# A change to a kernel

A Trainium2 kernel in Tile. Each change is traced through the code before it is run; then its result is given, and at the end why.

## The inputs

From the reference program:

~~~python
D_MODEL = 2048
BATCH = 1
SEQ = 256
DEPTH = 2
CHUNK = 64
N_META = 16
N_A_LAYERS = DEPTH // 2
N_B_LAYERS = DEPTH - N_A_LAYERS
SSD_EXPAND = 2
SSD_D_INNER = SSD_EXPAND * D_MODEL
SSD_HEADDIM = 64
SSD_HEADS = SSD_D_INNER // SSD_HEADDIM
SSD_GROUPS = 8
SSD_HEADS_PER_GROUP = SSD_HEADS // SSD_GROUPS
SSD_STATE = 128
SSD_CONV = 4
SSD_CONV_DIM = SSD_D_INNER + 2 * SSD_GROUPS * SSD_STATE
SSD_IN_DIM = SSD_D_INNER + SSD_CONV_DIM + SSD_HEADS
SB_HEAD_DIM = 128
SB_HEADS = D_MODEL // SB_HEAD_DIM
SB_WIDTH = SB_HEADS * SB_HEAD_DIM
Q_BLOCK = 128
FFN_HIDDEN = -(-8 * D_MODEL // (3 * 256)) * 256
EPS = 1e-6
kernel_name = "yoco_ssd_stickbreaking_hybrid"
_drawn_inputs = setup_inputs
def setup_inputs(seed: int = 0) -> dict:
    key = jax.random.key(seed)
    ks = jax.random.split(key, 24)
    f32 = jnp.float32
    def nrm(k, shape, scale):
        return jax.random.normal(k, shape, f32) * scale
    x = nrm(ks[0], (BATCH, SEQ, D_MODEL), 1.0)
    meta_tokens = nrm(ks[1], (N_META, D_MODEL), 1.0)
    norm_mix = 1.0 + nrm(ks[2], (DEPTH, D_MODEL), 0.02)
    norm_ffn = 1.0 + nrm(ks[3], (DEPTH, D_MODEL), 0.02)
    ssd_in_proj = nrm(ks[4], (N_A_LAYERS, D_MODEL, SSD_IN_DIM), D_MODEL ** -0.5)
    ssd_conv_w = nrm(ks[5], (N_A_LAYERS, SSD_CONV, SSD_CONV_DIM), SSD_CONV ** -0.5)
    ssd_conv_b = nrm(ks[6], (N_A_LAYERS, SSD_CONV_DIM), 0.02)
    dt0 = jnp.exp(jax.random.uniform(ks[7], (N_A_LAYERS, SSD_HEADS), f32,
                                     math.log(1e-3), math.log(1e-1)))
    ssd_dt_bias = dt0 + jnp.log(-jnp.expm1(-dt0))
    ssd_a_log = jnp.log(jax.random.uniform(ks[8], (N_A_LAYERS, SSD_HEADS), f32, 1.0, 16.0))
    ssd_d = 1.0 + nrm(ks[9], (N_A_LAYERS, SSD_HEADS), 0.02)
    ssd_norm = 1.0 + nrm(ks[10], (N_A_LAYERS, SSD_D_INNER), 0.02)
    ssd_out_proj = nrm(ks[11], (N_A_LAYERS, SSD_D_INNER, D_MODEL), SSD_D_INNER ** -0.5)
    kv_norm = 1.0 + nrm(ks[12], (D_MODEL,), 0.02)
    w_kv = nrm(ks[13], (D_MODEL, 2 * SB_WIDTH), D_MODEL ** -0.5)
    sb_w_q = nrm(ks[14], (N_B_LAYERS, D_MODEL, SB_WIDTH), D_MODEL ** -0.5)
    sb_w_o = nrm(ks[15], (N_B_LAYERS, SB_WIDTH, D_MODEL), SB_WIDTH ** -0.5)
    ffn_gate_up = nrm(ks[16], (DEPTH, D_MODEL, 2 * FFN_HIDDEN), D_MODEL ** -0.5)
    ffn_down = nrm(ks[17], (DEPTH, FFN_HIDDEN, D_MODEL), FFN_HIDDEN ** -0.5)
    final_norm = 1.0 + nrm(ks[18], (D_MODEL,), 0.02)
    return {"x": x, "meta_tokens": meta_tokens, "norm_mix": norm_mix, "norm_ffn": norm_ffn,
            "ssd_in_proj": ssd_in_proj, "ssd_conv_w": ssd_conv_w, "ssd_conv_b": ssd_conv_b,
            "ssd_dt_bias": ssd_dt_bias, "ssd_a_log": ssd_a_log, "ssd_d": ssd_d,
            "ssd_norm": ssd_norm, "ssd_out_proj": ssd_out_proj, "kv_norm": kv_norm,
            "w_kv": w_kv, "sb_w_q": sb_w_q, "sb_w_o": sb_w_o, "ffn_gate_up": ffn_gate_up,
            "ffn_down": ffn_down, "final_norm": final_norm}
def setup_inputs(seed=0):
    import zlib
    import numpy as np
    out = dict(_drawn_inputs(seed))
    spreads = {}
    factors = {'norm_ffn': 3.654,
     'ssd_d': 4.469,
     'ssd_norm': 3.376,
     'kv_norm': 19.421,
     'final_norm': 8.083}
    for name, (base, spread) in spreads.items():
        noise = np.random.default_rng([zlib.crc32(name.encode()), seed]).standard_normal(out[name].shape)
        drawn = base * np.exp(spread * noise) if base else spread * noise
        out[name] = __import__('jax').numpy.asarray(drawn.astype(out[name].dtype))
    for name, factor in factors.items():
        out[name] = (out[name] * factor).astype(out[name].dtype)
    return out
~~~

## The kernel

This version passes the check below. Lines that stand in the diff are not repeated here, as marked.

~~~python
from contextlib import ExitStack
import concourse.bass as bass
import concourse.tile as tile
from concourse import mybir
F32 = mybir.dt.float32
F32R = mybir.dt.float32r
AF = mybir.ActivationFunctionType
ALU = mybir.AluOpType
PSUM = bass.MemoryType.PSUM
DRAM = bass.MemoryType.DRAM
P = 128
D = 2048
KD = D // P
SEQ = 256
META = 16
T = SEQ + META
G = 8
HPG = 8
HD = 64
NH = G * HPG
DI = 4096
GT = DI // G // P
FF = 5632
KF = FF // P
CONV = 4
EPS = 1e-6
WC = 8
BLK = [(0, 128), (128, 256), (256, 272)]
OQ = 128
SCALE = 128 ** -0.5
NEG = -1e30
FILLERS = 4
def trunk(tc, a, out):
    nc = tc.nc
    V, S, PE = nc.vector, nc.scalar, nc.tensor
    with tc.tile_pool(name="const", bufs=1) as cp, \
            tc.tile_pool(name="up", bufs=1) as upool, \
# ... lines 38 to 49 stand in the diff
        nc.scalar.dma_start(gd, a["gd"])
        hd = cp.tile([NH, 2], F32, name="hd")
        nc.scalar.dma_start(hd, a["hd"])
        ones = cp.tile([P, P], F32, name="ones")
        V.memset(ones, 1.0)
        epst = cp.tile([P, 1], F32, name="epst")
        V.memset(epst, EPS)
        ident = cp.tile([P, P], F32, name="ident")
        nc.gpsimd.memset(ident, 0.0)
        nc.gpsimd.affine_select(out=ident, in_=ident, compare_op=ALU.not_equal, fill=1.0,
                                base=0, pattern=[[-1, P]], channel_multiplier=1)
        causal = cp.tile([P, P], F32, name="causal")
        nc.gpsimd.memset(causal, 1.0)
        nc.gpsimd.affine_select(out=causal, in_=causal, compare_op=ALU.is_ge, fill=0.0,
                                base=0, pattern=[[1, P]], channel_multiplier=-1)
        sel = cp.tile([P, P], F32, name="sel")
        nc.gpsimd.memset(sel, 1.0)
        nc.gpsimd.affine_select(out=sel, in_=sel, compare_op=ALU.is_ge, fill=0.0,
                                base=-(P - 1), pattern=[[0, P]], channel_multiplier=1)
        uid = [0]
        def nm(s):
            uid[0] += 1
            return f"{s}_{uid[0]}"
# ... lines 73 to 78 stand in the diff
            V.tensor_tensor(out=lo[:, :n, :m], in0=raw[:, :n, :m],
                            in1=hi[:, :n, :m].bitcast(F32), op=ALU.subtract)
            return hi, lo
        def mac(ps, hi, lo, j, xs, k, first, last, m=P):
            xh, xl = xs(k)
            PE.matmul(ps, hi[:, j, :m], xh, start=first, stop=False)
            PE.matmul(ps, hi[:, j, :m], xl, start=False, stop=False)
            PE.matmul(ps, lo[:, j, :m], xh, start=False, stop=last)
        def project(src, K, xs, n, m=P):
            ps = pp.tile([P, 512], F32, tag="pp", name=nm("pp"))
            o = ps[:m, :n]
            for k0 in range(0, K, WC):
                c = min(WC, K - k0)
                hi, lo = weights(src, k0, c, m)
# ... lines 93 to 99 stand in the diff
                for i, src in enumerate(srcs):
                    if k0 == 0:
                        pss.append(pp.tile([P, 512], F32, tag="pp", name=nm("pp")))
# ... lines 103 to 108 stand in the diff
            V.scalar_tensor_tensor(out=dst[:, 1, k, :], in0=src, scalar=gcol,
                                   in1=dst[:, 0, k, :].bitcast(F32),
                                   op0=ALU.mult, op1=ALU.subtract)
        def sumsq(acc, src, first):
            n = src.shape[-1]
            if first:
                S.activation(acc, src, AF.Square)
            else:
                sq = sp.tile([P, T], F32, tag="sq", name=nm("sq"))
                S.activation(sq[:, :n], src, AF.Square)
# ... lines 119 to 144 stand in the diff
            wT = q0.tile([P, 3, NH], F32, name="wT")
            ybuf = {}
            with tc.tile_pool(name="dtp", bufs=1) as dq:
                psd = project(a["w_dt"], KD, xs0, T, NH)
                v = dq.tile([NH, T], F32, name="v")
                V.tensor_tensor(out=v, in0=psd, in1=rB[:NH], op=ALU.mult)
                V.tensor_scalar(v, v, hd[:, 0:1], None, ALU.add)
                e = dq.tile([NH, T], F32, name="e")
                S.activation(e, v, AF.Abs)
                S.activation(e, e, AF.Exp, scale=-1.0)
                den = dq.tile([NH, T], F32, name="den")
                V.tensor_scalar(den, e, 2.0, None, ALU.add)
                V.reciprocal(den, den)
                V.tensor_tensor(out=e, in0=e, in1=den, op=ALU.mult)
                s2 = dq.tile([NH, T], F32, name="s2")
                V.tensor_tensor(out=s2, in0=e, in1=e, op=ALU.mult)
                V.tensor_scalar(den, s2, 1.0 / 17.0, None, ALU.mult)
                for c in (15, 13, 11, 9, 7, 5, 3):
                    V.scalar_tensor_tensor(out=den, in0=den, scalar=1.0 / c, in1=s2,
                                           op0=ALU.add, op1=ALU.mult)
                V.scalar_tensor_tensor(out=den, in0=den, scalar=1.0, in1=e,
                                       op0=ALU.add, op1=ALU.mult)
                V.tensor_scalar(v, v, 0.0, None, ALU.max)
                dt = dq.tile([NH, T], F32, name="dt")
                V.scalar_tensor_tensor(out=dt, in0=den, scalar=2.0, in1=v,
                                       op0=ALU.mult, op1=ALU.add)
                na = dq.tile([NH, 1], F32, name="na")
                S.activation(na, hd[:, 1:2], AF.Exp)
                da = dq.tile([NH, T], F32, name="da")
                V.tensor_scalar(da, dt, na, -1.0, ALU.mult, ALU.mult)
                cum = dq.tile([NH, T], F32, name="cum")
                for b0, b1 in BLK:
                    V.tensor_tensor_scan(cum[:, b0:b1], ones[:NH, :b1 - b0], da[:, b0:b1],
                                         0.0, ALU.mult, ALU.add)
                nc.sync.dma_start(cumD, cum)
                pt = ptp.tile([P, 512], F32, tag="pt", name=nm("pt"))
                for b, (b0, b1) in enumerate(BLK):
                    n = b1 - b0
                    PE.transpose(pt[:n, b * NH:(b + 1) * NH], cum[:, b0:b1], ident[:NH, :NH])
                    PE.transpose(pt[:n, (3 + b) * NH:(4 + b) * NH], dt[:, b0:b1], ident[:NH, :NH])
                for b, (b0, b1) in enumerate(BLK):
# ... lines 186 to 192 stand in the diff
                V.tensor_tensor(out=wT[:, 0:2, :], in0=lst, in1=cumT[:, 0:2, :], op=ALU.subtract)
                S.activation(wT[:, 0:2, :], wT[:, 0:2, :], AF.Exp)
                V.tensor_tensor(out=wT[:, 0:2, :], in0=wT[:, 0:2, :], in1=dtT[:, 0:2, :], op=ALU.mult)
                S.activation(lst[:, 1, :], lst[:, 1, :], AF.Exp)
# ... lines 197 to 213 stand in the diff
                for i in range(1, CONV):
                    V.scalar_tensor_tensor(out=ca, in0=xi[:, i:i + T], scalar=cw[:, i, ct:ct + 1],
# ... lines 216 to 242 stand in the diff
                V.tensor_tensor(out=cb[:16, 416:432], in0=pc[:16, 416:432], in1=causal[:16, :16], op=ALU.mult)
# ... lines 244 to 297 stand in the diff
                    V.scalar_tensor_tensor(out=yt, in0=xc[:, j, :], scalar=gd[:, 0, c:c + 1], in1=py[:, :T],
                                           op0=ALU.mult, op1=ALU.add)
# ... lines 300 to 307 stand in the diff
                    V.scalar_tensor_tensor(out=zs[:, j, :], in0=zs[:, j, :], scalar=gd[:, 1, c:c + 1], in1=rg,
                                           op0=ALU.mult, op1=ALU.mult)
                    S.copy(yb[:, 0, j, :], zs[:, j, :])
                    V.tensor_tensor(out=yb[:, 1, j, :], in0=zs[:, j, :], in1=yb[:, 0, j, :].bitcast(F32),
                                    op=ALU.subtract)
                ybuf[g] = yb
            def out_project(g0, u_next):
                last = u_next is not None
                def xs(k):
                    t = ybuf[g0 + k // GT]
                    return t[:, 0, k % GT, :], t[:, 1, k % GT, :]
                def finish(m, ps):
                    V.tensor_tensor(out=h[:, m, :], in0=ps, in1=h[:, m, :], op=ALU.add)
                    if last:
                        split_scaled(u_next, m, h[:, m, :], gam[:, 2, m:m + 1])
                        sumsq(acc, h[:, m, :], m == 0)
# ... lines 324 to 341 stand in the diff
                    tc.tile_pool(name=f"fft{layer}", bufs=2) as ft:
                hid = fp.tile([P, 2, KF, n], F32R, name=f"hid{layer}")
# ... lines 344 to 355 stand in the diff
                    S.copy(hid[:, 0, m, :], ut)
                    V.tensor_tensor(out=hid[:, 1, m, :], in0=ut, in1=hid[:, 0, m, :].bitcast(F32),
                                    op=ALU.subtract)
                hx = hilo(hid)
                nb = FILLERS
                for i, ps in enumerate(project_block([dn[m] for m in range(nb)], KF, hx, n)):
                    finish(i, ps)
                for m in range(nb, KD):
                    finish(m, project(dn[m], KF, hx, n))
        ukv = [None]
        def finish0(m, ps):
            if m == 0:
                ukv[0] = upool.tile([P, 2, KD, T], F32R, tag="u", name="ukv")
            V.tensor_tensor(out=h[:, m, :], in0=ps, in1=h[:, m, :], op=ALU.add)
            split_scaled(ukv[0], m, h[:, m, :], gam[:, 4, m:m + 1])
# ... lines 371 to 380 stand in the diff
            ob = b1p.tile([P, 2, KD, SEQ], F32R, name="ob")
            L0, L1 = META + 128, T
            W = L0 + L1
            mask = b1p.tile([P, W], F32, name="mask")
            nc.gpsimd.memset(mask, 0.0)
            for c0, c1, base in ((0, L0, META), (L0, W, META + 128)):
                nc.gpsimd.affine_select(out=mask[:, c0:c1], in_=mask[:, c0:c1], compare_op=ALU.is_gt,
                                        fill=NEG, base=base, pattern=[[-1, c1 - c0]], channel_multiplier=1)
            reset = b1p.tile([P, W], F32, name="reset")
            nc.gpsimd.memset(reset, 0.0)
# ... lines 391 to 397 stand in the diff
                V.tensor_tensor(out=sc, in0=psc[:, :W], in1=mask, op=ALU.add)
                kp = b2p.tile([P, W], F32, tag="kp", name=nm("kp"))
                S.activation(kp, sc, AF.Sigmoid, scale=-SCALE)
                S.activation(sc, sc, AF.Sigmoid, scale=SCALE)
                tl = b2p.tile([P, W], F32, tag="tl", name=nm("tl"))
                n = W - 1
# ... lines 404 to 411 stand in the diff
                PE.transpose(pb[:, 128:256], sc[:, L0 + META:L0 + META + 128], ident)
                PE.transpose(pb[:, 256:384], sc[:, L0 + META + 128:W], ident)
                aa = b2p.tile([META, SEQ], F32, tag="aa", name=nm("aa"))
# ... lines 415 to 421 stand in the diff
                S.copy(ob[:, 0, m, :], po[:, :SEQ])
# ... lines 423 to 439 stand in the diff
                va = b2p.tile([META, P], F32, tag="va", name=nm("va"))
                vb = b2p.tile([P, 2, P], F32, tag="vb", name=nm("vb"))
                S.copy(va, pt[:META, 0:128])
                S.copy(vb, pt[:, 128:384].rearrange("p (b d) -> p b d", b=2))
                attend(m, kT, qT, va, vb)
            u = upool.tile([P, 2, KD, T], F32R, tag="u", name="u2")
            def finish_o(m, ps):
                hm = h[:, m, META:]
                V.tensor_tensor(out=hm, in0=ps, in1=hm, op=ALU.add)
                g1 = gam[:, 3, m:m + 1]
                S.activation(u[:, 0, m, META:], hm, AF.Identity, scale=g1)
                V.scalar_tensor_tensor(out=u[:, 1, m, META:], in0=hm, scalar=g1,
                                       in1=u[:, 0, m, META:].bitcast(F32), op0=ALU.mult, op1=ALU.subtract)
                sumsq(acc[:, META:], hm, m == 0)
            xo = hilo(ob)
            for i, ps in enumerate(project_block([a["w_o"][m] for m in range(FILLERS)], KD, xo, SEQ)):
# ... lines 456 to 474 stand in the diff
def columns(np, v):
    return v.reshape(-1, P).T
def arrange(inputs):
    import numpy as np
    i = {n: np.asarray(v) for n, v in inputs.items()}
    hT = np.concatenate([i["meta_tokens"], i["x"][0]], axis=0).T
    w_in = i["ssd_in_proj"][0]
    main = 2 * DI + 2 * G * P
    gammas = [i["norm_mix"][0], i["norm_mix"][1], i["norm_ffn"][0], i["norm_ffn"][1],
              i["kv_norm"], i["final_norm"]]
    conv = [i["ssd_conv_w"][0][t] for t in range(CONV)] + [i["ssd_conv_b"][0]]
    arrays = {
        "hT": hT.reshape(KD, P, T).transpose(1, 0, 2),
        "gam": np.stack([columns(np, g) for g in gammas], axis=1),
        "conv": np.stack([columns(np, c) for c in conv], axis=1),
        "gd": np.stack([columns(np, np.repeat(i["ssd_d"][0], HD)), columns(np, i["ssd_norm"][0])], axis=1),
        "hd": np.stack([i["ssd_dt_bias"][0], i["ssd_a_log"][0]], axis=1),
        "w_dt": w_in[:, main:].reshape(KD, P, NH).transpose(1, 0, 2),
        "w_in": tiled(np, w_in[:, :main]),
        "w_out": tiled(np, i["ssd_out_proj"][0]),
        "w_kv": tiled(np, i["w_kv"]),
        "w_q": tiled(np, i["sb_w_q"][0]),
        "w_o": tiled(np, i["sb_w_o"][0]),
        "w_gu": np.stack([tiled(np, i["ffn_gate_up"][l]) for l in range(2)]),
        "w_down": np.stack([tiled(np, i["ffn_down"][l]) for l in range(2)]),
    }
    return {n: np.ascontiguousarray(v) for n, v in arrays.items()}
def build(shapes):
    import concourse.bacc as bacc
    nc = bacc.Bacc("TRN2", target_bir_lowering=False, num_devices=1, dynamic_dma_scratch_size=1024)
    a = {n: nc.dram_tensor(n, s, F32, kind="ExternalInput").ap() for n, s in shapes.items()}
    out = nc.dram_tensor("out", (P, KD, SEQ), F32, kind="ExternalOutput").ap()
    with tile.TileContext(nc) as tc:
        trunk(tc, a, out)
    return nc
def kernel(**inputs):
    import numpy as np
    from concourse.bass_utils import run_bass_kernel_spmd
    arrays = arrange(inputs)
    nc = build({n: v.shape for n, v in arrays.items()})
    r = run_bass_kernel_spmd(nc, [arrays], core_ids=[0])
    got = r.results[0]["out"]
    return np.ascontiguousarray(got.transpose(1, 0, 2).reshape(D, SEQ).T)[None]
~~~

## The check

Each version is built for the chip and then run in the instruction-level simulator with its race detector on. The run must end, and the outputs must be finite and agree with the reference within bounds. A version can fail by a data race, a semaphore race, a deadlock, NaN or inf, wrong values, a read of memory that it has not written, or a refusal by the build. The simulator fills memory that was never written with NaN and refuses most reads of bytes that still belong to an earlier tile. Tile gives a tile its slot at its first write; tiles of one tag take their slots in the order in which the code first writes them, while other ready work may be reordered; a deadlock over slots is found when the kernel is built. The race detector takes semaphore waits and drains, with what follows from them, as order. Queue order serves between TensorE's matmuls and transposes, except in the row-tile case below; on another engine it does not order a compute instruction's write after an earlier compute instruction's read, whatever the distance. It also counts as data races, when nothing orders them, two engines on one PSUM bank and 32-partition quadrant, reads included; two matmuls from different row tiles of one tiling mode into one bank and quadrant; and two Pool instructions in which different Q7 cores both read or both write the same 16 partitions, the cores being counted from each operand's start partition. A wait on an engine's compute instruction covers its earlier compute instructions. Most reads of SBUF or PSUM bytes last written under another tensor's name are refused, padding included.

## Change 1, to the kernel above

~~~diff
--- before.py
+++ after.py
@@ -38,12 +38,11 @@
             tc.tile_pool(name="wt", bufs=1) as wp, \
             tc.tile_pool(name="st", bufs=2) as sp, \
             tc.tile_pool(name="dram", bufs=1, space=DRAM) as dp, \
-            tc.tile_pool(name="pp", bufs=4, space=PSUM) as pp:
+            tc.tile_pool(name="pp", bufs=4, space=PSUM) as pp, \
+            tc.tile_pool(name="pr", bufs=1, space=PSUM) as prp:
         h = cp.tile([P, KD, T], F32, name="h")
         gam = cp.tile([P, 6, KD], F32, name="gam")
-        nc.sync.dma_start(gam, a["gam"])
-        for q in range(4):
-            nc.sync.dma_start(h[:, 4 * q:4 * q + 4, :], a["hT"][:, 4 * q:4 * q + 4, :])
+        nc.scalar.dma_start(gam, a["gam"])
         cw = cp.tile([P, CONV + 1, 48], F32, name="cw")
         nc.scalar.dma_start(cw, a["conv"])
         gd = cp.tile([P, 2, 32], F32, name="gd")
@@ -73,6 +72,8 @@
         def weights(src, k0, n, m=P):
             raw = wp.tile([P, WC, P], F32, tag="raw", name=nm("raw"), bufs=5)
             nc.sync.dma_start(raw[:, :n, :m], src[:, k0:k0 + n, :])
+            return halves(raw, n, m)
+        def halves(raw, n, m=P):
             hi = wp.tile([P, WC, P], F32R, tag="hi", name=nm("hi"), bufs=5)
             S.copy(hi[:, :n, :m], raw[:, :n, :m])
             lo = wp.tile([P, WC, P], F32R, tag="lo", name=nm("lo"), bufs=4)
@@ -93,7 +94,7 @@
                 for j in range(c):
                     mac(o, hi, lo, j, xs, k0 + j, k0 + j == 0, k0 + j == K - 1, m)
             return o
-        def project_block(srcs, K, xs, n):
+        def project_block(srcs, K, xs, n, then=None):
             pss = []
             for k0 in range(0, K, WC):
                 c = min(WC, K - k0)
@@ -103,6 +104,8 @@
                     hi, lo = weights(src, k0, c)
                     for j in range(c):
                         mac(pss[i][:, :n], hi, lo, j, xs, k0 + j, k0 + j == 0, k0 + j == K - 1)
+                if k0 == 0 and then:
+                    then()
             return [p[:, :n] for p in pss]
         def split_scaled(dst, k, src, gcol):
             S.activation(dst[:, 0, k, :], src, AF.Identity, scale=gcol)
@@ -119,26 +122,49 @@
                 V.tensor_tensor(out=acc, in0=acc, in1=sq[:, :n], op=ALU.add)
         def rstd(dst, acc, width):
             n = acc.shape[-1]
-            ps = pp.tile([P, 512], F32, tag="pp", name=nm("pp"))
+            ps = prp.tile([P, 512], F32, tag="pr", name=nm("pr"))
             PE.matmul(ps[:, :n], ones, acc, start=True, stop=True)
-            sd = sp.tile([P, T], F32, tag="sd", name=nm("sd"))
-            S.activation(sd[:, :n], ps[:, :n], AF.Sqrt, bias=epst, scale=1.0 / width)
-            V.reciprocal(dst, sd[:, :n])
+            ms = sp.tile([P, T], F32, tag="ms", name=nm("ms"), bufs=1)[:, :n]
+            S.activation(ms, ps[:, :n], AF.Identity, bias=epst, scale=1.0 / width)
+            r0 = sp.tile([P, T], F32, tag="r0", name=nm("r0"), bufs=1)[:, :n]
+            S.activation(r0, ms, AF.Ln)
+            S.activation(r0, r0, AF.Exp, scale=-0.5)
+            r2 = sp.tile([P, T], F32, tag="sq", name=nm("r2"))[:, :n]
+            S.activation(r2, r0, AF.Square)
+            V.scalar_tensor_tensor(out=r2, in0=r2, scalar=-0.5, in1=ms, op0=ALU.mult, op1=ALU.mult)
+            V.scalar_tensor_tensor(out=dst, in0=r2, scalar=1.5, in1=r0, op0=ALU.add, op1=ALU.mult)
         rB = cp.tile([P, T], F32, name="rB")
         acc = cp.tile([P, T], F32, name="acc")
         def hilo(t, c0=0):
             return lambda k: (t[:, 0, k, c0:], t[:, 1, k, c0:])
         u = upool.tile([P, 2, KD, T], F32R, tag="u", name="u0")
-        for k in range(KD):
-            split_scaled(u, k, h[:, k, :], gam[:, 0, k:k + 1])
-            sumsq(acc, h[:, k, :], k == 0)
+        xs0 = hilo(u)
+        first = [pp.tile([P, 512], F32, tag="pp", name=nm("pp"))[:, :T] for _ in range(GT)]
+        for k in range(0, KD, 2):
+            nc.sync.dma_start(h[:, k:k + 2, :], a["hT"][:, k:k + 2, :])
+            raw = wp.tile([P, WC, P], F32, tag="raw", name=nm("raw"), bufs=5)
+            r4 = raw.rearrange("p (m k) c -> p m k c", m=GT)
+            nc.sync.dma_start(r4, a["w_in"][32:32 + GT, :, k:k + 2, :].rearrange("m p k c -> p m k c"))
+            for i in range(2):
+                split_scaled(u, k + i, h[:, k + i, :], gam[:, 0, k + i:k + i + 1])
+            hi, lo = halves(raw, WC)
+            for m in range(GT):
+                for i in range(2):
+                    mac(first[m], hi, lo, 2 * m + i, xs0, k + i, k + i == 0, k + i == KD - 1)
+            for i in range(2):
+                sumsq(acc, h[:, k + i, :], k + i == 0)
         rstd(rB, acc, D)
         with tc.tile_pool(name="ssd0", bufs=1) as q0, \
                 tc.tile_pool(name="ptr", bufs=1, space=PSUM) as ptp, \
-                tc.tile_pool(name="pcb", bufs=1, space=PSUM) as pcp, \
                 tc.tile_pool(name="py", bufs=2, space=PSUM) as pyp, \
                 ExitStack() as ctx:
-            xs0 = hilo(u)
+            xins = []
+            for i in range(4):
+                xi = q0.tile([P, T + CONV - 1], F32, name=f"xin{i}")
+                V.memset(xi[:, :CONV - 1], 0.0)
+                xins.append(xi)
+            for j in range(GT):
+                V.tensor_tensor(out=xins[j][:, CONV - 1:], in0=first[j], in1=rB, op=ALU.mult)
             cumD = dp.tile([NH, T], F32, name="cumD")
             cumT = q0.tile([P, 3, NH], F32, name="cumT")
             dtT = q0.tile([P, 3, NH], F32, name="dtT")
@@ -186,7 +212,7 @@
                     n = b1 - b0
                     V.tensor_copy(cumT[:n, b, :], pt[:n, b * NH:(b + 1) * NH])
                     V.tensor_copy(dtT[:n, b, :], pt[:n, (3 + b) * NH:(4 + b) * NH])
-                pl = pcp.tile([P, 512], F32, tag="pc", name=nm("pl"))
+                pl = pyp.tile([P, 512], F32, tag="py", name=nm("pl"))
                 PE.matmul(pl[:, :2 * NH], sel, cumT[:, 0:2, :], start=True, stop=True)
                 lst = dq.tile([P, 2, NH], F32, name="lst")
                 V.tensor_copy(lst, pl[:, :2 * NH].rearrange("p (b h) -> p b h", b=2))
@@ -197,17 +223,19 @@
                 V.tensor_tensor(out=wT[:, 2, :], in0=wT[:, 0, :], in1=lst[:, 1, :], op=ALU.mult)
             q1 = ctx.enter_context(tc.tile_pool(name="ssd1", bufs=1))
             q2 = ctx.enter_context(tc.tile_pool(name="ssd2", bufs=2))
-            xins = []
-            for i in range(3):
-                xi = q1.tile([P, T + CONV - 1], F32, name=f"xin{i}")
-                V.memset(xi[:, :CONV - 1], 0.0)
-                xins.append(xi)
             cnt = [0]
+            side = []
+            def pump(steps=1):
+                while side and steps:
+                    if next(side[0], True):
+                        side.pop(0)
+                    steps -= 1
             def conv_tile(ct, dst):
-                ps = project(a["w_in"][32 + ct], KD, xs0, T)
-                xi = xins[cnt[0] % 3]
+                xi = xins[cnt[0] % 4]
                 cnt[0] += 1
-                V.tensor_tensor(out=xi[:, CONV - 1:], in0=ps, in1=rB, op=ALU.mult)
+                if cnt[0] > GT:
+                    ps = project(a["w_in"][32 + ct], KD, xs0, T)
+                    V.tensor_tensor(out=xi[:, CONV - 1:], in0=ps, in1=rB, op=ALU.mult)
                 ca = q2.tile([P, T], F32, tag="ca", name=nm("ca"))
                 S.activation(ca, xi[:, 0:T], AF.Identity, scale=cw[:, 0, ct:ct + 1],
                              bias=cw[:, CONV, ct:ct + 1])
@@ -216,27 +244,71 @@
                                            in1=ca, op0=ALU.mult, op1=ALU.add)
                 S.activation(dst, ca, AF.Silu)
             def ssd_project(g):
+                xc = q2.tile([P, GT, T], F32, tag="xc", name=nm("xc"))
+                if g == 0:
+                    for j in range(GT):
+                        conv_tile(j, xc[:, j, :])
                 bc = q2.tile([P, 2, T], F32, tag="bc", name=nm("bc"))
                 conv_tile(32 + g, bc[:, 0, :])
+                pump()
                 conv_tile(40 + g, bc[:, 1, :])
-                xc = q2.tile([P, GT, T], F32, tag="xc", name=nm("xc"))
-                for j in range(GT):
-                    conv_tile(GT * g + j, xc[:, j, :])
+                pump()
+                if g > 0:
+                    for j in range(GT):
+                        conv_tile(GT * g + j, xc[:, j, :])
+                        pump()
                 zs = q2.tile([P, GT, T], F32, tag="zs", name=nm("zs"))
                 for j in range(GT):
                     ps = project(a["w_in"][GT * g + j], KD, xs0, T)
                     zt = q2.tile([P, T], F32, tag="zt", name=nm("zt"))
                     V.tensor_tensor(out=zt, in0=ps, in1=rB, op=ALU.mult)
                     S.activation(zs[:, j, :], zt, AF.Silu)
-                return bc, xc, zs
+                    pump()
+                side.append(ssd_scan(g, bc, xc, zs))
             def head_bcast(t, n, b, g):
                 return t[:n, b, HPG * g:HPG * (g + 1)].unsqueeze(2).to_broadcast([n, HPG, HD])
             def ssd_scan(g, bc, xc, zs):
                 gh = slice(HPG * g, HPG * (g + 1))
-                pc = pcp.tile([P, 512], F32, tag="pc", name=nm("pc"))
+                xd, xw, gm = [None] * 3, [None] * 3, [None] * 3
+                def transposed(b):
+                    b0, b1 = BLK[b]
+                    n = b1 - b0
+                    pt = ptp.tile([P, 512], F32, tag="pt", name=nm("pt"))
+                    for j in range(GT):
+                        PE.transpose(pt[:n, j * P:(j + 1) * P], xc[:, j, b0:b1], ident)
+                    return pt[:n].rearrange("p (h d) -> p h d", d=HD)
+                def scaled(ph, t, b, n, tag):
+                    x = q1.tile([P, HPG, HD], F32, tag=tag, name=nm("x"))
+                    V.tensor_tensor(out=x[:n], in0=ph, in1=head_bcast(t, n, b, g), op=ALU.mult)
+                    return x
+                def load_decay(b):
+                    b0, b1 = BLK[b]
+                    n = b1 - b0
+                    et = q2.tile([P, HPG, n], F32, tag=f"et{b // 2}", name=nm("et"), bufs=3 - b // 2)
+                    nc.sync.dma_start(et[:n], cumD[gh, b0:b1].partition_broadcast(n))
+                    gm[b] = et
+                def decay(b):
+                    n = BLK[b][1] - BLK[b][0]
+                    et = gm[b]
+                    for i in range(HPG):
+                        c = HPG * g + i
+                        S.activation(et[:n, i, :], et[:n, i, :], AF.Relu, scale=-1.0, bias=cumT[:n, b, c:c + 1])
+                    S.activation(et[:n], et[:n], AF.Exp, scale=-1.0)
+                def mix(b):
+                    n = BLK[b][1] - BLK[b][0]
+                    V.tensor_tensor(out=gm[b][:n], in0=gm[b][:n],
+                                    in1=cbd[b].unsqueeze(1).to_broadcast([n, HPG, n]), op=ALU.mult)
+                for b in range(3):
+                    load_decay(b)
+                ef = q2.tile([P, GT, T - OQ], F32, tag="ef", name=nm("ef"))
+                cv = cumD[gh, OQ:].rearrange("(j i) q -> i j q", i=2)
+                for i in range(2):
+                    nc.sync.dma_start(ef[i * HD:(i + 1) * HD], cv[i].partition_broadcast(HD))
+                pc = pyp.tile([P, 512], F32, tag="py", name=nm("pc"))
                 PE.matmul(pc[:, 0:272], bc[:, 0, 0:128], bc[:, 1, :], start=True, stop=True)
                 PE.matmul(pc[:, 272:416], bc[:, 0, 128:256], bc[:, 1, 128:], start=True, stop=True)
                 PE.matmul(pc[:16, 416:432], bc[:, 0, 256:], bc[:, 1, 256:], start=True, stop=True)
+                ph = transposed(0)
                 cb = q2.tile([P, 432], F32, tag="cb", name=nm("cb"))
                 V.tensor_tensor(out=cb[:, 0:128], in0=pc[:, 0:128], in1=causal, op=ALU.mult)
                 V.tensor_tensor(out=cb[:, 272:400], in0=pc[:, 272:400], in1=causal, op=ALU.mult)
@@ -244,54 +316,38 @@
                 S.copy(cb[:, 128:272], pc[:, 128:272])
                 S.copy(cb[:, 400:416], pc[:, 400:416])
                 cbd = [cb[:, 0:128], cb[:, 272:400], cb[:16, 416:432]]
-                xd, xw = [], []
-                for b, (b0, b1) in enumerate(BLK):
-                    n = b1 - b0
-                    pt = ptp.tile([P, 512], F32, tag="pt", name=nm("pt"))
-                    for j in range(GT):
-                        PE.transpose(pt[:n, j * P:(j + 1) * P], xc[:, j, b0:b1], ident)
-                    ph = pt[:n].rearrange("p (h d) -> p h d", d=HD)
-                    x1 = q1.tile([P, HPG, HD], F32, tag=f"xd{b}", name=nm("xd"))
-                    V.tensor_tensor(out=x1[:n], in0=ph, in1=head_bcast(dtT, n, b, g), op=ALU.mult)
-                    xd.append(x1)
-                    if b < 2:
-                        x2 = q1.tile([P, HPG, HD], F32, tag=f"xw{b}", name=nm("xw"))
-                        V.tensor_tensor(out=x2, in0=ph, in1=head_bcast(wT, n, b, g), op=ALU.mult)
-                        xw.append(x2)
-                    if b == 0:
-                        x3 = q1.tile([P, HPG, HD], F32, tag="xw2", name=nm("xw"))
-                        V.tensor_tensor(out=x3, in0=ph, in1=head_bcast(wT, n, 2, g), op=ALU.mult)
-                        xw2 = x3
-                gm = []
-                for b, (b0, b1) in enumerate(BLK):
-                    n = b1 - b0
-                    et = q2.tile([P, HPG, n], F32, tag=f"et{b // 2}", name=nm("et"), bufs=3 - b // 2)
-                    nc.sync.dma_start(et[:n], cumD[gh, b0:b1].partition_broadcast(n))
-                    for i in range(HPG):
-                        V.tensor_scalar(et[:n, i, :], et[:n, i, :], cumT[:n, b, HPG * g + i:HPG * g + i + 1],
-                                        0.0, ALU.subtract, ALU.min)
-                    S.activation(et[:n], et[:n], AF.Exp)
-                    V.tensor_tensor(out=et[:n], in0=et[:n],
-                                    in1=cbd[b].unsqueeze(1).to_broadcast([n, HPG, n]), op=ALU.mult)
-                    gm.append(et)
-                ef = q2.tile([P, GT, T - OQ], F32, tag="ef", name=nm("ef"))
-                cv = cumD[gh, OQ:].rearrange("(j i) q -> i j q", i=2)
-                for i in range(2):
-                    nc.sync.dma_start(ef[i * HD:(i + 1) * HD], cv[i].partition_broadcast(HD))
+                decay(0)
+                yield
+                xd[0] = scaled(ph, dtT, 0, P, "xd0")
+                xw[0] = scaled(ph, wT, 0, P, "xw0")
+                xw[2] = scaled(ph, wT, 2, P, "xw2")
+                yield
+                ph = transposed(1)
+                mix(0)
+                xd[1] = scaled(ph, dtT, 1, P, "xd1")
+                xw[1] = scaled(ph, wT, 1, P, "xw1")
+                decay(1)
+                decay(2)
                 S.activation(ef, ef, AF.Exp)
+                yield
+                ph = transposed(2)
+                mix(1)
+                mix(2)
+                xd[2] = scaled(ph, dtT, 2, 16, "xd2")
+                yield
                 ga = sp.tile([P, T], F32, tag="ga", name=nm("ga"))
                 for j in range(GT):
                     py = pyp.tile([P, 512], F32, tag="py", name=nm("py"))
+                    hp = slice(2 * j, 2 * j + 2)
                     for i in range(2):
-                        hh = 2 * j + i
                         for b, (b0, b1) in enumerate(BLK):
                             n = b1 - b0
-                            PE.matmul(py[i * HD:(i + 1) * HD, b0:b1], xd[b][:n, hh, :], gm[b][:n, hh, :],
-                                      start=True, stop=True)
+                            PE.matmul(py[i * HD:(i + 1) * HD, b0:b1], xd[b][:n, 2 * j + i, :],
+                                      gm[b][:n, 2 * j + i, :], start=True, stop=True)
                     o = T
-                    PE.matmul(py[:, o:o + 128], xw[0][:, 2 * j:2 * j + 2, :], cb[:, 128:256], start=True, stop=True)
-                    PE.matmul(py[:, o + 128:o + 144], xw2[:, 2 * j:2 * j + 2, :], cb[:, 256:272], start=True, stop=False)
-                    PE.matmul(py[:, o + 128:o + 144], xw[1][:, 2 * j:2 * j + 2, :], cb[:, 400:416], start=False, stop=True)
+                    PE.matmul(py[:, o:o + 128], xw[0][:, hp, :], cb[:, 128:256], start=True, stop=True)
+                    PE.matmul(py[:, o + 128:o + 144], xw[2][:, hp, :], cb[:, 256:272], start=True, stop=False)
+                    PE.matmul(py[:, o + 128:o + 144], xw[1][:, hp, :], cb[:, 400:416], start=False, stop=True)
                     V.tensor_tensor(out=ef[:, j, :], in0=py[:, T:T + T - OQ], in1=ef[:, j, :], op=ALU.mult)
                     yt = q2.tile([P, T], F32, tag="yt", name=nm("yt"))
                     c = GT * g + j
@@ -300,8 +356,10 @@
                     V.tensor_tensor(out=yt[:, OQ:], in0=yt[:, OQ:], in1=ef[:, j, :], op=ALU.add)
                     V.tensor_tensor(out=zs[:, j, :], in0=yt, in1=zs[:, j, :], op=ALU.mult)
                     sumsq(ga, zs[:, j, :], j == 0)
+                    yield
                 rg = sp.tile([P, T], F32, tag="rg", name=nm("rg"))
                 rstd(rg, ga, DI // G)
+                yield
                 yb = q2.tile([P, 2, GT, T], F32R, tag="yb", name=nm("yb"), bufs=4)
                 for j in range(GT):
                     c = GT * g + j
@@ -324,18 +382,16 @@
                 for m in range(KD):
                     src = a["w_out"][m][:, GT * g0:GT * g0 + 2 * GT, :]
                     finish(m, project(src, 2 * GT, xs, T))
-            held = {}
+                    if m % 2:
+                        pump()
             for g in range(G):
-                held[g] = ssd_project(g)
-                if g >= 1:
-                    ssd_scan(g - 1, *held.pop(g - 1))
+                ssd_project(g)
                 if g in (3, 5):
                     out_project(g - 3, None)
-            ssd_scan(G - 1, *held.pop(G - 1))
             out_project(4, None)
+            pump(100)
             u = upool.tile([P, 2, KD, T], F32R, tag="u", name="u1")
             out_project(6, u)
-        rstd(rB, acc, D)
         def ffn(layer, u, t0, finish):
             n = T - t0
             with tc.tile_pool(name=f"ffn{layer}", bufs=1) as fp, \
@@ -344,12 +400,14 @@
                 gu, dn = a["w_gu"][layer], a["w_down"][layer]
                 r = rB[:, t0:]
                 xs = hilo(u, t0)
+                pre = project_block([gu[0], gu[KF], gu[1], gu[KF + 1]], KD, xs, n,
+                                    lambda: rstd(r, acc[:, t0:], D))
                 for m in range(KF):
-                    pg = project(gu[m], KD, xs, n)
+                    pg = pre.pop(0) if pre else project(gu[m], KD, xs, n)
                     gt = ft.tile([P, n], F32, tag="gt", name=nm("gt"))
                     V.tensor_tensor(out=gt, in0=pg, in1=r, op=ALU.mult)
                     S.activation(gt, gt, AF.Silu)
-                    pu = project(gu[KF + m], KD, xs, n)
+                    pu = pre.pop(0) if pre else project(gu[KF + m], KD, xs, n)
                     ut = ft.tile([P, n], F32, tag="ut", name=nm("ut"))
                     V.tensor_tensor(out=ut, in0=pu, in1=r, op=ALU.mult)
                     V.tensor_tensor(out=ut, in0=ut, in1=gt, op=ALU.mult)
@@ -371,10 +429,9 @@
             sumsq(acc, h[:, m, :], m == 0)
         ffn(0, u, 0, finish0)
         ukv = ukv[0]
-        rstd(rB, acc, D)
         with tc.tile_pool(name="att1", bufs=1) as b1p, \
                 tc.tile_pool(name="att2", bufs=2) as b2p, \
-                tc.tile_pool(name="psa", bufs=1, space=PSUM) as pap:
+                tc.tile_pool(name="psa", bufs=3, space=PSUM) as pap:
             uq = b1p.tile([P, 2, KD, SEQ], F32R, name="uq")
             for k in range(KD):
                 split_scaled(uq, k, h[:, k, META:], gam[:, 1, k:k + 1])
@@ -391,7 +448,7 @@
             nc.gpsimd.memset(reset[:, L0 - 1:L0], 1.0)
             xkv, xq = hilo(ukv), hilo(uq)
             def attend(m, kT, qT, va, vb):
-                psc = pap.tile([P, 512], F32, tag="psc", name=nm("psc"))
+                psc = pap.tile([P, 512], F32, tag="at", name=nm("psc"))
                 PE.matmul(psc[:, :L0], qT[:, 0:128], kT[:, :L0], start=True, stop=True)
                 PE.matmul(psc[:, L0:W], qT[:, 128:256], kT, start=True, stop=True)
                 sc = b2p.tile([P, W], F32, tag="sc", name=nm("sc"))
@@ -404,8 +461,8 @@
                 V.tensor_tensor_scan(tl[:, n - 1::-1], kp[:, n:0:-1], reset[:, n - 1::-1],
                                      1.0, ALU.mult, ALU.max)
                 V.tensor_tensor(out=sc[:, :n], in0=sc[:, :n], in1=tl[:, :n], op=ALU.mult)
-                pa = pap.tile([P, 512], F32, tag="pa", name=nm("pa"))
-                pb = pap.tile([P, 512], F32, tag="pb", name=nm("pb"))
+                pa = pap.tile([P, 512], F32, tag="at", name=nm("pa"))
+                pb = pap.tile([P, 512], F32, tag="at", name=nm("pb"))
                 PE.transpose(pa[:META, 0:128], sc[:, 0:META], ident)
                 PE.transpose(pa[:META, 128:256], sc[:, L0:L0 + META], ident)
                 PE.transpose(pb[:, 0:128], sc[:, META:L0], ident)
@@ -415,7 +472,7 @@
                 ab = b2p.tile([P, 384], F32, tag="ab", name=nm("ab"))
                 S.copy(aa, pa[:META, :SEQ])
                 S.copy(ab, pb[:, :384])
-                po = pap.tile([P, 512], F32, tag="po", name=nm("po"))
+                po = pap.tile([P, 512], F32, tag="at", name=nm("po"))
                 PE.matmul(po[:, :SEQ], va, aa, start=True, stop=False)
                 PE.matmul(po[:, :SEQ], vb[:, 0, :], ab[:, 0:256], start=False, stop=False)
                 PE.matmul(po[:, 128:SEQ], vb[:, 1, :], ab[:, 256:384], start=False, stop=True)
@@ -423,17 +480,18 @@
                 V.tensor_tensor(out=ob[:, 1, m, :], in0=po[:, :SEQ], in1=ob[:, 0, m, :].bitcast(F32),
                                 op=ALU.subtract)
             pend = None
+            pre = project_block([a["w_kv"][0], a["w_kv"][KD]], KD, xkv, T, lambda: rstd(rB, acc, D))
             for m in range(KD):
-                pk = project(a["w_kv"][m], KD, xkv, T)
+                pk = pre.pop(0) if pre else project(a["w_kv"][m], KD, xkv, T)
                 kT = b2p.tile([P, T], F32, tag="kT", name=nm("kT"))
                 V.tensor_tensor(out=kT, in0=pk, in1=rB, op=ALU.mult)
-                pv = project(a["w_kv"][KD + m], KD, xkv, T)
+                pv = pre.pop(0) if pre else project(a["w_kv"][KD + m], KD, xkv, T)
                 vT = b2p.tile([P, T], F32, tag="vT", name=nm("vT"))
                 V.tensor_tensor(out=vT, in0=pv, in1=rB, op=ALU.mult)
                 pq = project(a["w_q"][m], KD, xq, SEQ)
                 qT = b2p.tile([P, SEQ], F32, tag="qT", name=nm("qT"))
                 V.tensor_tensor(out=qT, in0=pq, in1=rB[:, META:], op=ALU.mult)
-                pt = pap.tile([P, 512], F32, tag="po", name=nm("pt"))
+                pt = pap.tile([P, 512], F32, tag="at", name=nm("pt"))
                 PE.transpose(pt[:META, 0:128], vT[:, 0:META], ident)
                 PE.transpose(pt[:, 128:256], vT[:, META:META + 128], ident)
                 PE.transpose(pt[:, 256:384], vT[:, META + 128:], ident)
@@ -456,19 +514,20 @@
                 finish_o(i, ps)
             for m in range(FILLERS, KD):
                 finish_o(m, project(a["w_o"][m], KD, xo, SEQ))
-        rstd(rB[:, META:], acc[:, META:], D)
         def finish1(m, ps):
             hm = h[:, m, META:]
             V.tensor_tensor(out=hm, in0=ps, in1=hm, op=ALU.add)
             sumsq(acc[:, META:], hm, m == 0)
+            S.activation(hm, hm, AF.Identity, scale=gam[:, 5, m:m + 1])
+            if m == 0:
+                S.activation(warm, epst, AF.Ln)
+        warm = cp.tile([P, 1], F32, name="warm")
         ffn(1, u, META, finish1)
         rstd(rB[:, META:], acc[:, META:], D)
-        for m in range(KD):
-            hm = h[:, m, META:]
-            V.scalar_tensor_tensor(out=hm, in0=hm, scalar=gam[:, 5, m:m + 1], in1=rB[:, META:],
-                                   op0=ALU.mult, op1=ALU.mult)
-            if m % 4 == 3:
-                nc.sync.dma_start(out[:, m - 3:m + 1, :], h[:, m - 3:m + 1, META:])
+        for m in range(0, KD, 4):
+            hm = h[:, m:m + 4, META:]
+            V.tensor_tensor(out=hm, in0=hm, in1=rB[:, META:].unsqueeze(1).to_broadcast([P, 4, SEQ]), op=ALU.mult)
+            nc.sync.dma_start(out[:, m:m + 4, :], hm)
 def tiled(np, w):
     k, m = w.shape
     return np.ascontiguousarray(w.reshape(k // P, P, m // P, P).transpose(2, 1, 0, 3))
~~~

### Trace

1. Hunks, in order.
 - Pools: new PSUM pool `pr`, one bank. `gam` moves to the scalar queue and the four `h` loads go.
 - `weights` is cut into the load and `halves`. `project_block` gains `then`.
 - `rstd`: bank from `pr`; `ms`, `r0` (one buffer each) and `r2` (tag `sq`) replace `sd`; Ln/Exp with one Newton step.
 - Prologue: `first`, four `pp` banks, accumulated over k while `h` and packed weights load. `xins` becomes four tiles in `q0`. Pool `pcb` goes; `pl` and `pc` use tag `py`.
 - `conv_tile` skips the projection for its first four calls. `ssd_scan` becomes a generator driven by `pump`.
 - `ffn` and attention call `project_block` with `rstd` inside. Attention PSUM becomes one tag `at` with 3 slots.
 - Epilogue: gamma goes into `h` in `finish1`, plus a `warm` tile; the final multiply is broadcast over four tiles.

2. PSUM banks. SSD: pp 4 + pr 1 + ptr 1 + py 2 = 8. FFN: 5. Attention: 4 + 1 + psa 3 = 8. The Trainium skill gives 8 banks. Full, and not over.

3. SBUF, SSD phase, in bytes per partition, with small tiles rounded to 32.
 - const: 17408 + 384 + 960 + 256 + 32 + 512 + 32 + 3·512 + 2·1088 + 32 (`warm`) = 23328.
 - `u` 34816; `wt` 14·4096 = 57344.
 - `st`: `sq` 2176, `ms` + `r0` 2176, `ga` 2176, `rg` 2176 = 8704. Running sum: 124192.
 - `q0`: 3·768 + 4·1120 = 6784. `q1`: 6·2048 = 12288.
 - `q2`: ca 2176, bc 4352, xc 8704, zs 8704, zt 2176, cb 3456, et0 12288, et1 1024, ef 4608, yt 2176, yb 34816 = 84480.
 - Total 227744. 224 KiB is 229376; less `dynamic_dma_scratch_size=1024` it is 228352. About 600 bytes remain, and growth over the passing version is 1152. It fits if that scratch is the only large reservation. `dtp` is closed before `q1` opens. FFN: 124192 + 95744 + 4352 = 224288, which fits too.

4. Prologue. `w_in` is tiled as [m, p, k, c]. The slice [4,128,2,128], rearranged to `p m k c`, matches `r4` [128,4,2,128]. k and c are contiguous on both sides, so each (p, m) is a run of 256 elements. `raw` index (m k) is 2m + k, and `mac` takes `2 * m + i`: the same. k = 0: start is true at k + i = 0 only. k = 8: neither flag. k = 14, i = 1: 15 == KD − 1, stop. Each `first[m]` has its own bank, so no start clears another group's bits. Could four held `pp` banks block `rstd`? It draws from `prp`. The banks are drained by `in0=first[j], in1=rB` before `project(a["w_dt"]...)` asks for one. No slot cycle.

5. `rstd` values. ms = ps/width + eps; r0 = exp(−0.5 ln ms); r2 = r0² · (−0.5) · ms; dst = (r2 + 1.5)·r0. This is Newton for ms^−0.5 and removes most of the table error. ms is at least 1e-6, so Ln is finite. `r2` takes its `sq` slot in code order and its last read is the last line. `ms`, `r0` and the `pr` bank have one slot each, and every call ends its reads before the next call writes. Both Vector operations read SBUF only; PSUM is read once, by ScalarE.

6. `conv_tile`. Calls 1 to 4 are `conv_tile(j, ...)` for g = 0, with `xins[0..3]` holding w_in[32 + j], which is what ct = j wants. Call 5 has cnt 5 > 4, projects, and writes `xins[0]` after call 1's reads, which Tile orders. The pad columns were memset once and are never rewritten. Closed.

7. Generator count. Yields: after `decay(0)`, after the xd0/xw scaling, after the `ef` exponential, after `mix(2)`, four in the j loop, one after `rstd`: nine, so the tenth `next` finishes it. `next` gives None on a yield and True at exhaustion, so `pop` happens only at the end. `ssd_project(g)` for g > 0 pumps 1 + 1 + 4 + 4 = 10, so scan g − 1 ends inside it, before the append. Is a `ybuf` missing?
 - g = 3: `out_project(0)` needs 0 and 1, present; its 8 pumps advance scan 3, which ends two pumps into g = 4.
 - g = 5: scan 4 is done; needs 2 and 3, present.
 - After the loop: `out_project(4)` needs 4 and 5; scan 6 ended in g = 7. Scan 7 gets 8 pumps, then `pump(100)` ends it, and `out_project(6)` has 6 and 7.

8. Slots across the interleaving. yb has 4: yb 4 is first written in g = 5, after `out_project(0)` read yb 0. yb 5 comes in g = 6, after `out_project(2)`; yb 6 and yb 7 take slots freed by those two. xc, bc and zs have 2, holding scan g − 1 and project g; the one before is finished. `ptr` has one bank: `pt` of step 1 is read in step 2, before `transposed(1)`; that one is read in step 3 before `transposed(2)`. `py`: `pc` is consumed in step 1, and the j tiles alternate. et0 has 3: the next scan takes the spare and then slots whose matmuls were coded earlier. A waiting `et` load on the sync queue holds only later loads, which those matmuls do not need. No deadlock.

9. Scan arithmetic. Old: exp(min(et − cumT, 0)). New: `AF.Relu, scale=-1.0, bias=cumT` gives max(cumT − et, 0), then exp of its negative: equal, and at most 1. Block 2 uses 16 partitions throughout: `gm[2][:16]`, `xd[2][:16]`, `cumT[:16]`. `xw[2]` uses `wT[:, 2, :]` on the block 0 transpose, as the removed `xw2` did. `cb` columns 128:272 and 400:416 come from columns of `pc` that the first two matmuls wrote on all 128 partitions. Nothing unwritten is read.

10. `ffn`. `pre` is gu[0], gu[KF], gu[1], gu[KF + 1], popped as pg, pu, pg, pu: m = 0 and 1. At m = 2 `project` takes a bank read at m = 0. `rstd` is coded after all four first blocks and before any use of `r`; for layer 1 both slices start at 16. `u` is not scaled by rB, so projecting early is valid. `finish0` rewrites `acc` only in the down projection, after that read. Attention pops pk then pv at m = 0, both using the new rB; `uq` does not need it.

11. `at` slots, m = 0, if they are freed in the order of their first writes: pt s0, psc s1, pa s2, pb s0, po s1, next pt s2. pb then follows the `va`/`vb` copies, po the `sc` read, the next pt the `aa` copy; each is coded before the write that waits. No operand of a freeing read depends on the waiting write.

12. Epilogue. `sumsq` reads `hm` before the in-place gamma activation, so the sum is of unscaled h. That is a ScalarE write after a ScalarE read, a dependency that Tile records. `warm` is Ln(1e-6), finite, bound before `ffn(1, ...)` runs. The final product is h·gamma·rB, [P,4,256] against a step-0 broadcast, and the store covers tiles m to m + 3.

13. Forecast. No fault was found. The riskiest new access is the generator's `yb` against `out_project`, closed by the ten pumps per `ssd_project` and `pump(100)`. The residual risk is the SBUF margin of about 600 bytes, which rests on reservations not printed. A pass is expected.

Verdict before the run: it passes the check (chance of passing: 87 in 100).

### Result

The version passed the check.

## Why change 1 passed

A near version deadlocked:

~~~text
DeadlockException: Deadlock detected!
Tile pp_44_429 (needed by I-430, InstMatmult from kernel.py::123) is waiting for a slot of tag 'pp' of pool 'pp' (bufs=4); all of that tag's slots are held by pp_1_99, pp_2_100, pp_3_101, pp_4_102.
Tile hi_76_719 (needed by I-720, InstTensorCopy from kernel.py::77) is waiting for a slot of tag 'hi' of pool 'wt' (bufs=5); all of that tag's slots are held by hi_50_462, hi_53_492, hi_65_621, hi_68_651, hi_73_689.
Tile lo_74_691 (needed by I-692, InstTensorTensor from kernel.py::79) is waiting for a slot of tag 'lo' of pool 'wt' (bufs=4); all of that tag's slots are held by lo_51_464, lo_54_494, lo_66_623, lo_69_653.
[cut]
~~~

From that version to this one (the hunks that bear on the fault; 11 others are left out):

~~~diff
--- before.py
+++ after.py
@@ -39,5 +39,6 @@
             tc.tile_pool(name="st", bufs=2) as sp, \
             tc.tile_pool(name="dram", bufs=1, space=DRAM) as dp, \
-            tc.tile_pool(name="pp", bufs=4, space=PSUM) as pp:
+            tc.tile_pool(name="pp", bufs=4, space=PSUM) as pp, \
+            tc.tile_pool(name="pr", bufs=1, space=PSUM) as prp:
         h = cp.tile([P, KD, T], F32, name="h")
         gam = cp.tile([P, 6, KD], F32, name="gam")
@@ -120,5 +123,5 @@
         def rstd(dst, acc, width):
             n = acc.shape[-1]
-            ps = pp.tile([P, 512], F32, tag="pp", name=nm("pp"))
+            ps = prp.tile([P, 512], F32, tag="pr", name=nm("pr"))
             PE.matmul(ps[:, :n], ones, acc, start=True, stop=True)
             ms = sp.tile([P, T], F32, tag="ms", name=nm("ms"), bufs=1)[:, :n]
@@ -154,7 +157,13 @@
         with tc.tile_pool(name="ssd0", bufs=1) as q0, \
                 tc.tile_pool(name="ptr", bufs=1, space=PSUM) as ptp, \
-                tc.tile_pool(name="pcb", bufs=1, space=PSUM) as pcp, \
                 tc.tile_pool(name="py", bufs=2, space=PSUM) as pyp, \
                 ExitStack() as ctx:
+            xins = []
+            for i in range(4):
+                xi = q0.tile([P, T + CONV - 1], F32, name=f"xin{i}")
+                V.memset(xi[:, :CONV - 1], 0.0)
+                xins.append(xi)
+            for j in range(GT):
+                V.tensor_tensor(out=xins[j][:, CONV - 1:], in0=first[j], in1=rB, op=ALU.mult)
             cumD = dp.tile([NH, T], F32, name="cumD")
             cumT = q0.tile([P, 3, NH], F32, name="cumT")
@@ -204,5 +213,5 @@
                     V.tensor_copy(cumT[:n, b, :], pt[:n, b * NH:(b + 1) * NH])
                     V.tensor_copy(dtT[:n, b, :], pt[:n, (3 + b) * NH:(4 + b) * NH])
-                pl = pcp.tile([P, 512], F32, tag="pc", name=nm("pl"))
+                pl = pyp.tile([P, 512], F32, tag="py", name=nm("pl"))
                 PE.matmul(pl[:, :2 * NH], sel, cumT[:, 0:2, :], start=True, stop=True)
                 lst = dq.tile([P, 2, NH], F32, name="lst")
@@ -215,9 +224,4 @@
             q1 = ctx.enter_context(tc.tile_pool(name="ssd1", bufs=1))
             q2 = ctx.enter_context(tc.tile_pool(name="ssd2", bufs=2))
-            xins = []
-            for i in range(3):
-                xi = q1.tile([P, T + CONV - 1], F32, name=f"xin{i}")
-                V.memset(xi[:, :CONV - 1], 0.0)
-                xins.append(xi)
             cnt = [0]
             side = []
@@ -227,10 +231,10 @@
                         side.pop(0)
                     steps -= 1
-            def conv_tile(ct, dst, ps=None):
-                if ps is None:
+            def conv_tile(ct, dst):
+                xi = xins[cnt[0] % 4]
+                cnt[0] += 1
+                if cnt[0] > GT:
                     ps = project(a["w_in"][32 + ct], KD, xs0, T)
-                xi = xins[cnt[0] % 3]
-                cnt[0] += 1
-                V.tensor_tensor(out=xi[:, CONV - 1:], in0=ps, in1=rB, op=ALU.mult)
+                    V.tensor_tensor(out=xi[:, CONV - 1:], in0=ps, in1=rB, op=ALU.mult)
                 ca = q2.tile([P, T], F32, tag="ca", name=nm("ca"))
                 S.activation(ca, xi[:, 0:T], AF.Identity, scale=cw[:, 0, ct:ct + 1],
@@ -244,5 +248,5 @@
                 if g == 0:
                     for j in range(GT):
-                        conv_tile(j, xc[:, j, :], first[j])
+                        conv_tile(j, xc[:, j, :])
                 bc = q2.tile([P, 2, T], F32, tag="bc", name=nm("bc"))
                 conv_tile(32 + g, bc[:, 0, :])
@@ -301,5 +305,5 @@
                 for i in range(2):
                     nc.sync.dma_start(ef[i * HD:(i + 1) * HD], cv[i].partition_broadcast(HD))
-                pc = pcp.tile([P, 512], F32, tag="pc", name=nm("pc"))
+                pc = pyp.tile([P, 512], F32, tag="py", name=nm("pc"))
                 PE.matmul(pc[:, 0:272], bc[:, 0, 0:128], bc[:, 1, :], start=True, stop=True)
                 PE.matmul(pc[:, 272:416], bc[:, 0, 128:256], bc[:, 1, 128:], start=True, stop=True)
~~~

The riskiest place is the prologue. `first` holds all four `pp` banks until its products are multiplied by `rB`, and `rB` comes from `rstd(rB, acc, D)`.

In the near version `rstd` took its own bank with `ps = pp.tile(...)`. The message reports `pp_44_429` waiting for tag `pp`, held by `pp_1_99` to `pp_4_102`. The name counter gives 4 `first` tiles, 8·3 `raw`/`hi`/`lo` tiles and 15 `sq` tiles, which is 43. Name 44 is therefore the bank of this `rstd`. The four banks wait for `rB`, and `rB` waits for a fifth bank.

The rule comes from the message and the code: a tag with `bufs=4` gives no fifth tile until a holder's last use, read or write, has finished. The `hi` and `lo` waits are likely consequences: `hi_50` and `lo_51` are the first weights of `project(a["w_dt"], ...)`.

Here `ps = prp.tile(...)` breaks the cycle. A second protection is `in0=first[j], in1=rB` coded before the `w_dt` projection, which itself needs a `pp` bank. The near version read `first` only in `conv_tile`, after that projection, so changing `rstd` alone would likely not have been enough (not run). Moving `xins` into `q0` makes the early read possible. Putting `pl` and `pc` on `py` frees the eighth bank.

On a chip. No chip run of this version is shown, and a pass in the simulator leaves that open.

The trace in hindsight. The forecast was right. Step 4 decided it: it asked whether four held `pp` banks could block `rstd`, and closed this with `prp` and the early reads before `project(a["w_dt"]...)`. Step 2 recounts to 8 banks in the SSD phase and 8 in attention. Step 3 recounts to 227744 bytes, 608 below 228352. Step 7 recounts to nine yields and ten pumps.



The result settles step 3's open doubt about unprinted reservations: the kernel fits. It also bears out the slot arguments of steps 8 and 11. Step 13 named the `ybuf` generator as the riskiest access, while the near run shows the prologue banks were the tighter place; step 4 had closed that one.

To carry over. When accumulators are held in every slot of a PSUM tag, list each tile of that tag first written before their last reads, including one inside a helper that produces an operand of those reads. Each that those reads depend on needs a slot besides those (another pool, another tag or more `bufs`), or the reads must come first.
